# A change to a kernel

A Trainium2 kernel in raw Bass. Each change is traced through the code before it is run; then its result is given, and at the end why.

## The inputs

From the reference program:

~~~python
D_MODEL = 1024
BATCH = 1
SEQ = 512
DEPTH = 2
N_MIXERS = 2
N_META = 16
N_HEADS = 8
HEAD_DIM = D_MODEL // (2 * N_HEADS)
V_DIM = 2 * HEAD_DIM
CONV_WIDTH = 3
CONV_GROUPS = 8
D_FF = 4 * D_MODEL
Q_BLOCK = 128
RMS_EPS = 1e-6
N_ATTN_LAYERS = (DEPTH + 1) // 2
N_CONV_LAYERS = DEPTH // 2
DEPTH_2 = 1
CHUNK = 64
D_MIX = D_MODEL
D_POOL = D_MIX // 2
POOL_WINDOWS = (2, 4, 8, 16)
N_POOL_GROUPS = len(POOL_WINDOWS)
POOL_GROUP = D_POOL // N_POOL_GROUPS
D_RWKV = D_MIX - D_POOL
RWKV_HEAD = 64
N_RWKV_HEADS = D_RWKV // RWKV_HEAD
DECAY_LORA = 64
AAA_LORA = 64
D_SHIFT = 3 * D_RWKV + DECAY_LORA + AAA_LORA
D_IN = 2 * D_POOL + D_SHIFT + D_RWKV
NORM_EPS = 1e-6
GN_EPS = 64e-5
_drawn_inputs = setup_inputs
def setup_inputs(seed=0):
    out = dict(first_inputs(seed))
    for name, value in second_inputs(seed + 1).items():
        if name != "x":
            out[name + "_2"] = value
    return out
def setup_inputs(seed=0):
    import zlib
    import numpy as np
    out = dict(_drawn_inputs(seed))
    spreads = {}
    factors = {'pool_scale_2': 7.931,
     'a0_2': 6.386,
     'k_k_2': 21.71,
     'k_a_2': 3.415,
     'gn_gain_2': 6.109,
     'gn_bias_2': 28.195}
    for name, (base, spread) in spreads.items():
        noise = np.random.default_rng([zlib.crc32(name.encode()), seed]).standard_normal(out[name].shape)
        drawn = base * np.exp(spread * noise) if base else spread * noise
        out[name] = __import__('jax').numpy.asarray(drawn.astype(out[name].dtype))
    for name, factor in factors.items():
        out[name] = (out[name] * factor).astype(out[name].dtype)
    return out
~~~

## The kernel

This version passes the check below. Parts that the changes do not touch are left out, as marked.

~~~python
from contextlib import ExitStack
import math
import numpy as np
import concourse.bass as bass
from concourse import mybir
F32 = mybir.dt.float32
F32R = mybir.dt.float32r
ACT = mybir.ActivationFunctionType
ALU = mybir.AluOpType
P = 128
D = 1024
KT = D // P
# ... lines 13 to 24 left out
BANK = 512
# ... lines 26 to 31 left out
C_IDENT, C_ONES, C_DIST = 0, P, 2 * P
# ... lines 33 to 36 left out
C_END = C_PFIX + 4 * 16
HD = 64
CH = 64
SUB = 16
NCH = SEQ // CH
PAIRS = 4
# ... lines 43 to 82 left out
def half_added(j, half):
    return j + 1 + (HELD - 1 if half else 0)
def held(cols, j, half):
    w = cols[1] - cols[0]
    first = SPLIT - cols[0]
    if half is None:
        return [(j, 0, 0, w)] if w <= BANK else [(j, 0, 0, first), ((6, 7, 4, 5)[j], 0, first, w)]
    if half == 0:
        return [(j, 0, 0, first)]
    return [(j, first, first, w)] if w <= BANK else [((6, 7, 4, 5)[j], 0, first, w)]
def program(nc, xT, vecs, consts, mats, weights, out):
    NBLK = weights.shape[0]
    with ExitStack() as whole:
        def sb(name, shape, dt=F32, ctx=whole):
            return ctx.enter_context(nc.sbuf_tensor(name, shape, dt))
        def sem(name):
            return whole.enter_context(nc.semaphore(name))
        hres = sb("hres", [P, KT, TOK])
        vec = sb("vec", [P, V_END])
        con = sb("con", [P, C_END])
        raw = sb("raw", [P, 2, D])
        whi = sb("whi", [P, 4, D], F32R)
        wlo = sb("wlo", [P, 4, D], F32R)
        sq = sb("sq", [P, 2, TOK])
# ... lines 107 to 112 stand in the diff
        warm = sb("warm", [P, 1])
        mat = sb("mat", [P, 2 * SEQ])
        first = ExitStack()
        xh = sb("xh", [P, KT, TOK], F32R, first)
        xl = sb("xl", [P, KT, TOK], F32R, first)
        NW = NEED[1] - NEED[0]
        ah = [sb("ah0", [P, KT, NW], F32R, first)]
        al = [sb("al0", [P, KT, NW], F32R, first)]
        with ExitStack() as attn:
            qT, kT, vT = (sb(n, [P, 2, TOK], F32, attn) for n in ("qT", "kT", "vT"))
            o_all = sb("o_all", [P, 2, 5, P], F32, attn)
            biasT = sb("biasT", [P, 2, TOK], F32, attn)
            negs = sb("negs", [P, 2, 2, TOK], F32, attn)
            prob = sb("prob", [P, 2, 2, TOK], F32, attn)
            aT = sb("aT", [P, 2, 5, P], F32, attn)
            vtok = sb("vtok", [P, 2, 5, P], F32, attn)
            o_sc = sb("o_sc", [P, 2, 5, P], F32, attn)
            o_sq = sb("o_sq", [P, P], F32, attn)
            nmax = sb("nmax", [P, 2, 40], F32, attn)
            den = sb("den", [P, 2, 40], F32, attn)
            rden = sb("rden", [P, 2, 40], F32, attn)
            coef = sb("coef", [P, 40], F32, attn)
            oss = sb("oss", [P, 40], F32, attn)
            orms = sb("orms", [P, 40], F32, attn)
# ... lines 137 to 147 left out
        with ExitStack() as tri:
# ... lines 149 to 152 left out
            DL = [mats_of(f"DL{x}") for x in range(2)]
            Dm, Ya, Yb, Zb = (mats_of(n) for n in ("Dm", "Ya", "Yb", "Zb"))
            PB2, PB4 = (mats_of(n, 2, 2, 4, CH) for n in ("PB2", "PB4"))
# ... lines 156 to 159 left out
        x2l = sb("x2l", [P, KT, SEQ], F32R, second)
        sg, av, cs, Gp, Gt, Gi, k2 = (sb(n, [P, SEQ], F32, second) for n in ("sg", "av", "cs", "Gp", "Gt", "Gi", "k2"))
        kn, tw = acc[:, 0:SEQ], con[0:HD, C_DIST:C_DIST + SEQ]
# ... lines 163 to 165 left out
        BK = sb("BK", [P, PAIRS, NCH, 2, CH], F32, second)
        bonus = sb("bonus", [P, PAIRS, SEQ], F32, second)
        g_end = sb("g_end", [P, PAIRS, NCH], F32, second)
# ... lines 169 to 187 left out
        x_hi = sem("x_hi"); x_ready = sem("x_ready")
# ... lines 189 to 209 left out
        def S(name):
            if name not in sems:
                sems[name] = sem(name)
            return sems[name]
        def bank(n):
            return (G[0][:, 0:BANK], G[0][:, BANK:], G[1][:, 0:BANK], G[1][:, BANK:], ST[:, 0:BANK], ST[:, BANK:],
                    PO[:], PV[:])[n]
        def squared_row(k, cols, half):
            return m[:, k, tokens(cols, half, cols[0])]
        def chunks(ap):
            return ap.rearrange("p (c t) -> p c t", t=CH)
        def col(v, p):
            return vec[:, v + p:v + p + 1]
        HALF = [slice(0, 4), slice(4, 8)]
        ROW = [slice(0, HD), slice(HD, P)]
        B_IN2, B_O2 = 192, 217
        ident = con[:, C_IDENT:C_IDENT + P]
        ones = con[:, C_ONES:C_ONES + P]
# ... lines 228 to 248 left out
        def squared_tile(c, j, s4):
            return sq[:, s4 % 2] if c == 0 and j in (2, 3) else t1[:, s4 % 2]
# ... lines 251 to 259 left out
            return META + P * i
        def score_start(i):
            return BANK - span(i) // 2 if span(i) > BANK else BANK
        TURNS = 3 * HEADS + 3
        def tiles(s):
            h, r = divmod(s - 2, 3)
            if not 0 <= h < HEADS:
                return []
            return [5 * h + i for i in ((0, 1), (2, 3), (4,))[r]]
        def qkv_acc(s):
            return G[s % 2 if s < 3 else 0]
        def meta_bank(i):
            return (PV, P) if i == 4 else (PO, 3 * P)
        def turned_head(s):
            h = HEADS - 1 if s == TURNS - 1 else (s - 7) // 3
            return h if (s % 3 == 1 and 0 <= h < HEADS - 1) or s == TURNS - 1 else None
        Z_SLOT = [0] + [i + p for p in range(PAIRS) for i in (1, 5, 9)]
        def feature_step(j):
            p, i = divmod(j - 2, 5)
            return (p, i) if j >= 2 and p < PAIRS else (None, None)
        START = [("gram", 0), ("gram", 1), ("lm", 0), ("lm", 1)]
        CHAIN = [("u", 0)] + [(n, c + d) for c in range(NCH - 1) for n, d in (("s", 0), ("u", 1))]
        NORM = ("y", "sq", "var", "sd", "rs", "sp", "gn", "bo", "ga")
        TAIL = CHAIN + [(n, 0) for n in NORM]
# ... lines 284 to 292 stand in the diff
            steps = [(system_, 0, *t) for t in START]
            for p in range(PAIRS):
                for word in PERIOD:
                    if word in tails:
                        q = p - 2 if word in LATE else p - 1
                        if q >= 0:
                            steps.append((tail_, q, *tails[word]))
                    elif word in starts:
                        if p + 1 < PAIRS:
                            steps.append((system_, p + 1, *starts[word]))
                    else:
                        steps.append((system_, p, word[:-1], int(word[-1])))
                    if p == 0 and word in MIXES:
                        steps.append((mix_, MIXES[word], "mix", 0))
            closing = {("u", 1): "bo", ("u", 2): "ga"}
            other = [(tail_, PAIRS - 2, "gn", 0)]
            for t in TAIL:
                other.append((tail_, PAIRS - 1, *t))
                if t in closing:
                    other.append((tail_, PAIRS - 2, closing[t], 0))
            ends, n = [], 0
            for i, t in enumerate(other):
                ends.append(t)
                more = min(n + (4 if i == 0 else 1 if i < len(other) - 11 else 2), O2_EARLY)
# ... lines 317 to 321 left out
        def alpha(p, x, c):
            return z[ROW[x], 1 + p, 1 + CH * c:1 + CH * c + CH]
        def rcv(p, x, c):
            return z[ROW[x], 5 + p, 1 + CH * c:1 + CH * c + CH]
# ... lines 326 to 329 left out
        def _(sp):
# ... lines 331 to 337 left out
            sp.dma_start(con[:, 0:C_DIST], consts[:, 0:C_DIST]).then_inc(con_loaded, 16)
# ... lines 339 to 342 left out
            sp.dma_start(con[:, C_DIST:C_BLK], consts[:, C_DIST:C_BLK]).then_inc(dist_loaded, 16)
            sp.dma_start(con[:, C_BLK:], consts[:, C_BLK:]).then_inc(con2_loaded, 16)
# ... lines 345 to 360 left out
        def _(pool):
# ... lines 362 to 376 left out
            pool.wait_ge(S("BK_ready"), 4 * PAIRS)
# ... lines 378 to 380 left out
            for g, w in enumerate(POOL_W):
                src = zu[:, g]
                for i in range(g + 1):
# ... lines 384 to 387 left out
                    nc.gpsimd.tensor_tensor(dst[:, PAD:], src[:, PAD:], src[:, PAD - sh:PAD + SEQ - sh], ALU.add)\
# ... lines 389 to 392 left out
                fix = con[:, C_PFIX + 16 * g:C_PFIX + 16 * g + 16]
# ... lines 394 to 407 left out
        def _(act):
            def split(b, s):
                if isinstance(b, int):
                    if b >= NBLK:
                        return
                    act.wait_ge(w_loaded[s % 2], 16 * (b // 2 + 1))
                    if b >= 4:
                        act.wait_ge(block_done, b - 3)
                nc.scalar.activation(whi[:, s], raw[:, s % 2], ACT.Copy).then_inc(hi_ready, 1)
            def step(b0, n, evac=None):
                def body(b, j, s):
                    if isinstance(b, int):
                        split(b + HELD, s)
# ... lines 421 to 443 left out
            def post_squares(b0, i, cols, layer, n):
                s = 2 * i + 2
                new = b0 + KT
                for j in range(KT - HELD):
                    split(b0 + j + HELD, j)
# ... lines 449 to 477 left out
                split(new, 0)
# ... lines 479 to 482 left out
                split(new + 1, 1)
# ... lines 484 to 486 left out
                split(new + 2, 2)
# ... lines 488 to 490 left out
                split(new + 3, 3)
# ... lines 492 to 503 left out
            def mlp(layer, cols, i, pre):
                b0 = B_MLP[layer]
                w = cols[1] - cols[0]
                for c in range(FF_CHUNKS + 1):
                    if c < FF_CHUNKS:
                        f = 5 * layer + c + 1
                        def up(b, j, s4):
                            act.wait_ge(tile_out, b + 1)
                            nc.scalar.activation(tile(ah[f % 2], j, slice(0, w)), squared_tile(c, j, s4)[:, 0:w], ACT.Square)\
                                .then_inc(a_hi, 1)
                            act.wait_ge(a_ready, j + (8 * f - 1))
                            nc.scalar.activation(act2[:, s4 % 2, 0:w], squared_tile(c, j, s4)[:, 0:w], ACT.Square)\
                                .then_inc(sqr_ready, 1)
                        if c == 0:
                            for j in range(8):
                                split(b0 + UP[c] + j + HELD, j % 4)
# ... lines 520 to 529 left out
            for k in range(KT):
                act.wait_ge(h_loaded[k], 16)
                nc.scalar.activation(xh[:, k], hres[:, k], ACT.Copy, scale=gain(0, 0, k)).then_inc(x_hi, 1)
                if k == 0:
                    split(0, 0)
                if k % 2:
                    nc.scalar.activation(first_square(k - 1), hres[:, k - 1], ACT.Square).then_inc(sq_ready, 1)
            split(1, 1)
# ... lines 538 to 540 left out
            split(2, 2)
# ... lines 542 to 584 left out
            for s in range(TURNS):
# ... lines 586 to 614 left out
                if s < 24:
                    split(s + 3, (s + 3) % 4)
# ... lines 617 to 621 left out
                if s % 3 == 1 and s < 24:
# ... lines 623 to 626 left out
                    nc.scalar.activation(biasT[:, h % 2], con[:, C_DIST:C_DIST + TOK], ACT.Copy, scale=slope)\
# ... lines 628 to 630 left out
            split(B_AO + 3, 3)
            post_squares(B_AO, 0, NEED, 0, 2)
            mlp(0, NEED, 1, (1, 0))
            for j in range(KT):
                for r in range(3):
                    b = B_CI + 3 * j + r
                    split(b + HELD, b % 4)
# ... lines 638 to 641 left out
            for j in range(25):
                split(B_IN2 + j + HELD, (B_IN2 + j) % 4)
                p, i = feature_step(j)
                if j == 1:
                    act.wait_ge(S("shifted"), 1)
                    nc.scalar.activation(tw[:], z[0:HD, 0, 1:], ACT.Tanh).then_inc(S("tanh_ready"), 1)
# ... lines 648 to 654 left out
                    act.wait_ge(S("shifted"), 3 * p + 2)
                    if p:
                        act.wait_ge(S("kk_ready"), p)
                    nc.scalar.activation(kn[:], z[:, 1 + p, 1:], ACT.Square, scale=col(V_KK, p)).then_inc(S("ksq_ready"), 1)
                if i == 1:
                    act.wait_ge(S("knorm_sum"), p + 1)
                    nc.scalar.activation(kn[:], bank(6), ACT.Sqrt).then_inc(S("kn_ready"), 1)
                    act.wait_ge(S("cp_ready"), p + 1)
                    nc.scalar.activation(Gt[:], cs[:], ACT.Exp, scale=-DECAY).then_inc(S("Gt_ready"), 1)
                    nc.scalar.activation(Gi[:], cs[:], ACT.Exp, scale=DECAY).then_inc(S("Gi_ready"), 1)
                    nc.scalar.activation(Gp[:], Gp[:], ACT.Exp, scale=-DECAY).then_inc(S("Gp_ready"), 1)
                for n in {20: range(4), 21: (4,), 22: (5,), 23: (6,), 24: (7,)}.get(j, ()):
                    act.wait_ge(tile_out, B_IN2 + 18 + n)
                    nc.scalar.activation(gate[:, n], gate[:, n], ACT.Silu).then_inc(S("gate_ready"), 1)
            def copy_out(need, n, done, dst, src):
                act.wait_ge(S(need), n)
                nc.scalar.activation(dst, src, ACT.Copy).then_inc(S(done), 1)
            def system(p, name, g):
                n2 = 2 * p + g + 1
                if name == "turn":
                    act.wait_ge(S("rv_turned"), p + 1)
                    for x in range(2):
                        nc.scalar.activation(UV[p % 2][x][ROW[1 - x]], chunks(bank(0))[ROW[1 - x]], ACT.Copy)\
# ... lines 678 to 689 stand in the diff
                    copy_out("td_ready", n2, "td_out", PB2[:, g, 0], chunks(bank(4 + g)[:, 0:4 * CH]))
                    if g == 1:
                        copy_out("w_ready", p + 1, "w_out", Wm, chunks(bank(0)))
                elif name == "ht":
                    copy_out("ht_ready", n2, "ht_out", B8[:, HALF[g]], chunks(bank(4 + g)[:, 0:4 * CH]))
                elif name == "q":
                    copy_out("q_ready", p + 1, "q_out", BK[:, p, :, 0, :], chunks(bank(4)))
                elif name == "pt":
                    copy_out("pt_ready", p + 1, "pt_out", BK[:, p, :, 1, :], chunks(bank(5)))
            def tail(p, name, c):
                if name == "sq":
                    act.wait_ge(S("y_ready"), p + 1)
                    nc.scalar.activation(gn_sq, bank(7), ACT.Square).then_inc(S("ysq_ready"), 1)
                    nc.scalar.activation(gn_y, bank(7), ACT.Copy).then_inc(S("yt_out"), 1)
                elif name == "u" and 0 < c < NCH - 1:
                    act.wait_ge(S("s_out"), (NCH - 1) * p + c)
                    nc.scalar.activation(Sg[:], state(p, c), ACT.Copy, scale=g_end[:, p, c:c + 1]).then_inc(S("sg_out"), 1)
                elif name == "sd":
                    act.wait_ge(S("gn_sum"), p + 1)
                    nc.scalar.activation(gn_root, bank(6)[:, 0:8], ACT.Sqrt, scale=1.0 / HD, bias=eps_t[:, 1:2])\
                        .then_inc(S("sd_ready"), 1)
            def last_high(k):
                if k < 4:
# ... lines 713 to 717 left out
            for steps in (STEPS, ENDS):
                for kind, n, name, g in steps:
                    if kind == system_:
                        system(n, name, g)
                        if n == PAIRS - 1 and name in ("z2", "q", "pt"):
                            last_high({"z2": g, "q": 2, "pt": 3}[name])
                    elif kind == tail_:
                        tail(n, name, g)
                        if n == PAIRS - 1 and name == "u" and g in HIGH:
                            last_high(HIGH[g])
                    elif kind == out_ and n % KT == KT - 1:
                        b = B_O2 + n // KT + 4
                        split(b, b % 4)
# ... lines 731 to 744 left out
        def _(dve):
# ... lines 746 to 756 left out
            def add_square(i, j, cols, half=None):
# ... lines 758 to 761 left out
                else:
                    dve.wait_ge(psq_added, POST_ADD * i + half_added(j, half) - 1)
                    nc.vector.tensor_tensor(acc[:, c], acc[:, c], sq[:, j % 2, c], ALU.add).then_inc(psq_added, 1)
            def tile_to_m(j, acc_of, c, pos, before, count):
# ... lines 766 to 768 left out
                else:
                    dve.wait_ge(tile_out, j + (before + 1))
                    nc.vector.tensor_tensor(mt, acc_of[:, pos], mt, ALU.add).then_inc(count, 1)
# ... lines 772 to 780 left out
            def last_tiles(i, b0, cols, before, norm, pre):
# ... lines 782 to 794 left out
                def residual(k, half):
                    c = tokens(cols, half)
                    dve.wait_ge(t1_ready, 2 * KT * i + KT * half + k + 1)
                    nc.vector.tensor_tensor(hres[:, k, c], hres[:, k, c], m[:, k, tokens(cols, half, cols[0])], ALU.add)\
# ... lines 799 to 847 left out
            def mlp(layer, cols, s):
# ... lines 849 to 851 left out
                for c in range(FF_CHUNKS):
                    if c < FF_CHUNKS:
                        f = 5 * layer + c + 1
                        n0 = 32 * layer + 8 * c
                        def low(j, s4):
                            dve.wait_ge(a_hi, j + (8 * f + 1))
                            dve.wait_ge(sqr_ready, j + (n0 + 1))
                            nc.vector.tensor_tensor(tile(al[f % 2], j, slice(0, w)), act2[:, s4 % 2, 0:w],
                                                    tile(ah[f % 2], j, slice(0, w)).bitcast(F32), ALU.subtract)\
                                .then_inc(a_ready, 1)
                        def evict(b, j, s4):
# ... lines 863 to 865 left out
                            pieces = [(G[s4 % 2][:, pos], slice(0, w))]
                            if c == 0:
                                pieces = held_tile(j, s4, cols)
                            for ps, o in pieces:
                                last = nc.vector.scalar_tensor_tensor(squared_tile(c, j, s4)[:, o], ps, 0.0,
# ... lines 871 to 873 left out
                        def up(b, j, s4):
                            evict(b, j, s4)
                            low(j, s4)
# ... lines 877 to 905 left out
            for a in range(2):
                nc.vector.tensor_tensor_reduce(lamt[:, a, :], lam[:, a, 0, :], lam[:, a, 1, :], 1.0, 0.0, ALU.mult,
                                               ALU.add, lamd[:, a:a + 1]).then_inc(lam_prod, 1)
# ... lines 909 to 925 left out
            def differences(t):
# ... lines 927 to 934 left out
                nc.vector.scalar_tensor_tensor(prob[0:rows, t % 2, 1, 0:w], prob[0:rows, t % 2, 1, 0:w],
                                               coef[0:rows, t:t + 1], prob[0:rows, t % 2, 0, 0:w],
                                               ALU.mult, ALU.add).then_inc(a_done, 1)
# ... lines 938 to 941 left out
            for s in range(TURNS):
                cur = tiles(s)
                if s == 2:
                    dve.wait_ge(lam_exp, 1)
                    nc.vector.tensor_scalar(lamd[:, 4:5], lamd[:, 3:4], lamd[:, 2:3], -LAM_INIT, ALU.subtract, ALU.add)\
# ... lines 947 to 950 left out
                for n in cur:
                    h, i = divmod(n, 5)
                    q0, rows = queries(i)
                    w = span(i)
                    sh = META + P * 3 - q0
                    dve.wait_ge(bias_ready, h + 1)
                    for c in range(2):
# ... lines 958 to 960 left out
                        nc.vector.tensor_tensor_reduce(negs[0:rows, n % 2, c, 0:w], (G[1], ST)[c][0:rows, score_start(i):score_start(i) + w],
                                                       biasT[0:rows, h % 2, sh:sh + w], -1.0, 3e38, ALU.add, ALU.min,
# ... lines 963 to 996 left out
            for j in range(KT):
# ... lines 998 to 1007 left out
                for i in (1, 2):
                    nc.vector.scalar_tensor_tensor(y, gated[:, i:i + SEQ], taps[i], y, ALU.mult, ALU.add)\
# ... lines 1010 to 1032 left out
            for j in range(25):
# ... lines 1034 to 1036 left out
                if 1 <= j <= 13:
# ... lines 1038 to 1045 left out
                    nc.vector.scalar_tensor_tensor(zi[:, 1:], t1[:, i % 2, PAD:], col(V_MU, Z_SLOT[i]), zi[:, 1:], ALU.mult,
                                                   ALU.add).then_inc(S("shifted"), 1)
                p, i = feature_step(j)
                if i == 2 and p or j == 4 + 5 * PAIRS:
# ... lines 1050 to 1055 left out
                if i == 1:
                    dve.wait_ge(S("sg_ready"), p + 1)
                    nc.vector.tensor_tensor_scan(cs[:], con[:, C_RESET:C_RESET + SEQ], sgs[p % 2], 0.0, ALU.mult, ALU.add)\
# ... lines 1059 to 1067 left out
                    nc.vector.scalar_tensor_tensor(k2[:], sgs[p % 2], 1.0, zk, ALU.add, ALU.mult).then_inc(S("k2_ready"), 1)
# ... lines 1069 to 1086 left out
                elif i == 4:
                    nc.vector.tensor_copy(g_end[:, p], chunks(Gt[:])[:, :, CH - 1]).then_inc(S("end_ready"), 1)
                    if p == PAIRS - 1:
                        for x in range(2):
                            eye = con[ROW[x], C_IDENT + HD * x:C_IDENT + HD * x + HD]
                            nc.vector.tensor_scalar(cen[ROW[x]], eye, 1.0 / HD, None, ALU.subtract)\
# ... lines 1093 to 1096 left out
                    for x in range(2):
                        r = ROW[x]
                        nc.vector.tensor_tensor(BK[r, p, :, x, :], chunks(avs[p % 2][r]), chunks(Gi[r]), ALU.mult)\
                            .then_inc(S("BK_ready"), 1)
                        nc.vector.tensor_tensor(BK[r, p, :, 1 - x, :], chunks(k2[r]), chunks(Gi[r]), ALU.mult)\
                            .then_inc(S("BK_ready"), 1)
            def mask(c0):
                return con[:, c0:c0 + CH].unsqueeze(1).to_broadcast([P, 4, CH])
            def system(p, name, k):
                n2 = 2 * p + k + 1
                def add_out(need, dst, base, based, done):
                    dve.wait_ge(S(need), n2)
                    dve.wait_ge(S(based), n2)
                    nc.vector.tensor_tensor(dst, chunks(bank(4 + k)[:, 0:4 * CH]), base[:, HALF[k]], ALU.add)\
                        .then_inc(S(done), 1)
                if name == "gram":
                    dve.wait_ge(S("gram_ready"), n2)
                    for x in range(2):
                        r = ROW[x]
                        gram = bank(2 * (1 - x) + k).rearrange("p (c t) -> p c t", t=2 * CH)
                        nc.vector.tensor_tensor(MR[p % 2][x][:, HALF[k]], gram[:, :, CH:], mask(C_MR), ALU.mult)\
                            .then_inc(S("gram_out"), 1)
                        nc.vector.tensor_tensor(DL[x][:, HALF[k]], gram[:, :, 0:CH], mask(C_MDL + CH * x), ALU.mult)\
                            .then_inc(S("gram_out"), 1)
                        nc.vector.tensor_tensor(ET[r, HALF[k], :], gram[r, :, 0:CH], mask(C_ME)[r], ALU.mult)\
                            .then_inc(S("gram_out"), 1)
                elif name == "lm":
                    dve.wait_ge(S("lm_ready"), n2)
                    nc.vector.tensor_tensor(Dm[:, HALF[k]], chunks(bank(4 + k)[:, 0:4 * CH]), mask(C_MD), ALU.mult)\
                        .then_inc(S("D_out"), 1)
                elif name == "turn":
                    dve.wait_ge(S("gram_out"), 12 * (p + 1))
                    for x in range(2):
# ... lines 1130 to 1138 stand in the diff
                    add_out("y4_ready", Yb[:, HALF[k]], Ya, "y3_out", "y4_out")
                elif name == "z1":
                    add_out("z1_ready", Ya[:, HALF[k]], Yb, "y4_out", "z1_out")
                elif name == "z2":
                    add_out("z2_ready", Zb[:, HALF[k]], Yb, "y4_out", "z2_out")
                elif name == "z3":
                    add_out("z3_ready", Ya[:, HALF[k]], Yb, "y4_out", "z3_out")
            def tail(p, name, c):
                U = UV[p % 2]
                if name == "u":
                    if c == 0:
                        dve.wait_ge(S("q_out"), p + 1)
                        for x in range(2):
                            nc.vector.tensor_copy(U[x][ROW[x], 0, :], BK[ROW[x], p, 0, 0, :]).then_inc(S("u_out"), 1)
                        return
                    dve.wait_ge(S("u_ready"), (NCH - 1) * p + c)
                    for x in range(2):
                        nc.vector.tensor_tensor(U[x][ROW[x], c, :], bank(6)[ROW[x], 0:CH], BK[ROW[x], p, c, 0, :], ALU.add)\
                            .then_inc(S("u_out"), 1)
                elif name == "s":
                    end = g_end[:, p, c:c + 1]
                    dve.wait_ge(S("s_ready"), (NCH - 1) * p + c + 1)
                    if c == 0:
                        nc.vector.tensor_scalar(state(p, 1), bank(6)[:, CH:2 * CH], end, None, ALU.mult)\
                            .then_inc(S("s_out"), 1)
                    else:
                        dve.wait_ge(S("sg_out"), (NCH - 2) * p + c)
                        nc.vector.scalar_tensor_tensor(state(p, c + 1), bank(6)[:, CH:2 * CH], end, Sg[:], ALU.mult, ALU.add)\
                            .then_inc(S("s_out"), 1)
                elif name == "rs":
                    dve.wait_ge(S("sd_ready"), p + 1)
                    nc.vector.reciprocal(gn_rstd, gn_root).then_inc(S("rs_ready"), 1)
                elif name == "gn":
                    dve.wait_ge(S("yt_out"), p + 1)
                    dve.wait_ge(S("gn_spread"), p + 1)
                    nc.vector.scalar_tensor_tensor(gn_c, gn_y, col(V_GG, p), bank(6), ALU.mult, ALU.mult)\
                        .then_inc(S("yn_ready"), 1)
                elif name == "bo":
                    dve.wait_ge(S("yn_ready"), p + 1)
                    nc.vector.scalar_tensor_tensor(gn_c, gn_c, col(V_GB, p), bonus[:, p], ALU.add, ALU.add)\
                        .then_inc(S("yw_ready"), 1)
                elif name == "ga":
                    dve.wait_ge(S("yw_ready"), p + 1)
                    dve.wait_ge(S("gate_ready"), 5 + p)
                    nc.vector.tensor_tensor(z[:, 5 + p, 1:], gn_c, gate[:, 4 + p], ALU.mult).then_inc(S("yb_ready"), 1)
            def last_low(k):
                src = zu[:, k, PAD:] if k < 4 else z[:, 1 + k, 1:]
                dve.wait_ge(x_hi, x_base(5) + k + 1)
                nc.vector.tensor_tensor(x2l[:, k, :], src, x2h[:, k, :].bitcast(F32), ALU.subtract)\
                    .then_inc(x_ready, 1)
            for steps in (STEPS, ENDS):
                for kind, n, name, g in steps:
                    if kind == system_:
                        system(n, name, g)
                        if n == PAIRS - 1 and name == "q":
# ... lines 1194 to 1205 stand in the diff
                        dve.wait_ge(S("gate_ready"), n + 1)
                        nc.vector.scalar_tensor_tensor(zu[:, n, PAD:], bank(6 + n % 2), col(V_POOL, n), gate[:, n], ALU.mult,
                                                       ALU.mult).then_inc(S("ya_ready"), 1)
            last_low(KT - 1)
            for j in range(KT):
                if j < OPEN:
                    dve.wait_ge(S("sum_ready"), j + 1)
                else:
                    dve.wait_ge(block_done, B_O2 + j + 1)
                nc.vector.tensor_tensor(hres[:, j, META:], bank(j), hres[:, j, META:], ALU.add).then_inc(tile_out, 1)
                if j >= 1:
                    add_square(4, j - 1, OUT)
            dve.wait_ge(rms_ready, stat_count(9))
            nc.vector.reciprocal(rstd[:, 1, 0:4], rms[:, 0:4]).then_inc(rstd_ready, 1)
            dve.wait_ge(S("rstd_spread"), 1)
            for k in ALONE:
                nc.vector.scalar_tensor_tensor(hres[:, k, META:], hres[:, k, META:], col(V_FG, k), G[0][:, BANK:], ALU.mult,
                                               ALU.mult).then_inc(S("out_ready"), 1)
        @block.tensor
        def _(pe):
            def first_sums(g):
                pe.wait_ge(sq_ready, 2 * g + 2)
                pe.wait_ge(odd_ready, 2 * g + 2)
# ... lines 1229 to 1391 left out
            def scores(n):
                h, i = divmod(n, 5)
                q0, rows = queries(i)
# ... lines 1395 to 1404 left out
                split = BANK - score_start(i)
                for k0, k1, p0 in [(0, split, BANK - split), (split, w, BANK)] if split else [(0, w, BANK)]:
                    for c in range(2):
                        f = slice(64 * c, 64 * c + 64)
                        last = nc.tensor.matmul((G[1], ST)[c][0:rows, p0:p0 + k1 - k0], qT[f, h % 2, q0:q0 + rows],
# ... lines 1410 to 1446 left out
            def turn_head(h, s):
                pe.wait_ge(osc_ready, 5 * (h + 1))
                pe.wait_ge(negs_ready, 10 * HEADS if s >= TURNS - 2 else 2 * tiles(s)[0])
                for i in range(5):
                    q0, rows = queries(i)
                    p0 = q0 + BANK - SPLIT
# ... lines 1453 to 1589 left out
            blk = con[:, C_BLK:C_BLK + P]
            pe.wait_ge(con2_loaded, 16)
            pe.wait_ge(mat_loaded, 16)
            def mm(out_, lhsT, rhs, start=True, stop=True):
                return nc.tensor.matmul(out_, lhsT, rhs, start=start, stop=stop)
            for j in range(25):
# ... lines 1596 to 1606 left out
                if i == 0:
# ... lines 1608 to 1613 left out
                    mm(bank(4), mat[0:HD, ps], tw[:]).then_inc(S("ww_ready"), 1)
                    mm(bank(5), mat[HD:P, ps], z[HD:P, 0, 1:]).then_inc(S("aa_ready"), 1)
                elif i == 1:
# ... lines 1617 to 1619 left out
                    mm(bank(6), blk, kn[:]).then_inc(S("knorm_sum"), 1)
                if i == 1 and p or j == 3 + 5 * PAIRS:
# ... lines 1622 to 1625 left out
                    mm(bank(7), blk, sgs[q % 2]).then_inc(S("bonus_sum"), 1)
            def both(out_, lhsT, rhs, g):
                for c in range(4 * g, 4 * g + 4):
                    for x in range(2):
                        last = mm(out_(x, c), lhsT(x, c), rhs(x, c))
                return last
            def eye(x, c):
                return con[ROW[x], C_IDENT + HD * x:C_IDENT + HD * x + HD]
            def at4(b):
                return lambda x, c: bank(b + c // 4)[ROW[x], CH * (c % 4):CH * (c % 4) + CH]
            def at8(b, swap=False):
                return lambda x, c: bank(b)[ROW[1 - x if swap else x], CH * c:CH * c + CH]
            def of(t):
                return lambda x, c: t[ROW[x], c, :]
            def kind_of(t, kind):
                return lambda x, c: t[ROW[x], c // 4, kind, c % 4, :]
            def system(p, name, g):
                n2 = 2 * p + g + 1
                DT = lambda x, c: DL[x][ROW[x], c, :]
                LakT = lambda x, c: DL[x][ROW[1 - x], c, :]
                al = lambda x, c: alpha(p, x, c)
                halves = range(2)
                if name == "gram":
                    if p == 0 and g == 0:
                        pe.wait_ge(S("BK_ready"), 4 * PAIRS + 2)
                        pe.wait_ge(tile_out, B_IN2 + 25)
                    elif p:
                        pe.wait_ge(S(("w_out", "bk_out")[g]), (1 + g) * p)
                    for c in range(4 * g, 4 * g + 4):
                        for x in range(2):
                            last = mm(bank(2 * (1 - x) + g)[:, 2 * CH * (c % 4):2 * CH * (c % 4 + 1)]
                                      .rearrange("p (k t) -> p k t", t=CH), BK[ROW[x], p, c].rearrange("p k t -> p (k t)"),
                                      z[ROW[x], 1 + p:6 + p:4, 1 + CH * c:1 + CH * c + CH])
                    last.then_inc(S("gram_ready"), 1)
                elif name == "lm":
                    if p:
                        pe.wait_ge(S(("q_out", "pt_out")[g]), p)
                    both(at4(4), al, lambda x, c: BK[ROW[x], p, c, x, :], g).then_inc(S("lm_ready"), 1)
                elif name == "turn":
                    pe.wait_ge(S("gram_out"), 12 * p + 12)
                    pe.wait_ge(S("bonus_ready"), PAIRS)
                    for c in range(NCH):
                        for x in range(2):
                            v = mm(at8(0, True)(x, c), z[ROW[x], 9 + p, 1 + CH * c:1 + CH * c + CH], cen[ROW[x]])
                        for x in range(2):
                            a = mm(at8(1)(x, c), al(x, c), eye(x, c))
                    v.then_inc(S("rv_turned"), 1)
                    a.then_inc(S("at_turned"), 1)
                elif name == "D2":
# ... lines 1675 to 1685 stand in the diff
                    for c in range(NCH):
                        for x in range(2):
                            last = nc.tensor.transpose(bank(x)[:, CH * c:CH * c + CH],
# ... lines 1689 to 1701 stand in the diff
                elif name == "y3":
                    pe.wait_ge(S("d4_out"), n2)
                    pe.wait_ge(S("y2_out"), n2)
                    both(at4(4), kind_of(PB4, 0), of(Yb), g).then_inc(S("y3_ready"), 1)
                elif name == "y4":
                    pe.wait_ge(S("y3_out"), n2)
                    pe.wait_ge(S("d8_out"), n2)
                    both(at4(4), of(B8), of(Ya), g).then_inc(S("y4_ready"), 1)
                elif name == "td":
                    pe.wait_ge(S("bk_out"), 2 * p + 1)
                    pe.wait_ge(S("y4_out"), n2)
                    for c in range(4 * g, 4 * g + 4):
                        for x in range(2):
                            t = mm(at4(4)(x, c), of(Yb)(x, c), eye(x, c))
                        for x in range(2):
                            w = mm(at8(0)(x, c), LakT(x, c), UV[p % 2][x][ROW[1 - x], c, :])
                    t.then_inc(S("td_ready"), 1)
                    if g == 1:
                        w.then_inc(S("w_ready"), 1)
                elif name == "ht":
                    pe.wait_ge(S("td_out"), n2)
                    both(at4(4), of(ET), kind_of(PB2, 0), g).then_inc(S("ht_ready"), 1)
                elif name in ("z1", "z2", "z3"):
                    need, src = {"z1": ("ht_out", Yb), "z2": ("z1_out", Ya), "z3": ("z2_out", Zb)}[name]
                    pe.wait_ge(S(need), n2)
                    both(at4(4), of(B8), of(src), g).then_inc(S(name + "_ready"), 1)
                elif name == "q":
                    pe.wait_ge(S("z3_out"), 2 * p + 2)
                    pe.wait_ge(S("w_out"), p + 1)
                    for h in halves:
                        last = both(at8(4), of(Ya), of(Wm), h)
                    last.then_inc(S("q_ready"), 1)
                elif name == "pt":
                    pe.wait_ge(S("bk_out"), 2 * p + 2)
                    for h in halves:
                        last = both(at8(5), of(at_), of(Ya), h)
                    last.then_inc(S("pt_ready"), 1)
            def from_state(p, c):
                for x in range(2):
                    mm(at8(7)(x, c), state(p, c)[ROW[x]], rcv(p, x, c), stop=False)
            def from_chunk(p, c):
                for x in range(2):
                    last = mm(at8(7)(x, c), UV[p % 2][x][:, c, :], MR[p % 2][x][:, c, :], start=c == 0)
                return last
            def tail(p, name, c):
                U = UV[p % 2]
                if name == "u" and c:
# ... lines 1749 to 1751 left out
                    for x in range(2):
                        last = mm(bank(6)[ROW[x], 0:CH], BK[ROW[x], p, c, 1, :], state(p, c)[ROW[x]])
                    last.then_inc(S("u_ready"), 1)
                    from_state(p, c)
                elif name == "s":
# ... lines 1757 to 1759 left out
                    for x in range(2):
                        last = mm(bank(6)[ROW[x], CH:2 * CH], BKt[p % 2][x][:, c, :], U[x][:, c, :])
# ... lines 1762 to 1768 left out
                elif name == "var":
                    pe.wait_ge(S("ysq_ready"), p + 1)
                    for t in range(4):
                        last = mm(bank(6)[:, 2 * t:2 * t + 2], gn_sq[:, P * t:P * t + P], con[:, C_BLK:C_BLK + P:HD])
                    last.then_inc(S("gn_sum"), 1)
                elif name == "sp":
                    pe.wait_ge(S("rs_ready"), p + 1)
                    for t in range(4):
                        for x in range(2):
                            rs = gn_rstd[:, 2 * t + x:2 * t + x + 1].to_broadcast([P, HD])
                            last = mm(bank(6)[ROW[x], P * t:P * t + P], rs, ident)
                    last.then_inc(S("gn_spread"), 1)
            def last_tile(i):
# ... lines 1782 to 1786 left out
                if (o, k) == (0, 0):
                    pe.wait_ge(S("q_out"), PAIRS)
                    pe.wait_ge(S("pt_out"), PAIRS)
                if (o, k) == (OPEN, 0):
                    pe.wait_ge(S("yn_ready"), PAIRS)
                w, ws = (B_O2 + i // KT) % 4, slice(P * (i % KT), P * (i % KT) + P)
                for q, (wt, xt) in enumerate(((whi, x2h), (whi, x2l), (wlo, x2h))):
                    last = mm(bank(o), wt[:, w, ws], xt[:, k, :], k == 0 and q == 0, k == KT - 1 and q == 2)
# ... lines 1795 to 1798 left out
            for steps in (STEPS, ENDS):
                for kind, n, name, g in steps:
                    if kind == system_:
                        system(n, name, g)
                    elif kind == tail_:
                        tail(n, name, g)
                    elif kind == out_:
                        last_tile(n)
                    else:
# ... lines 1808 to 1810 left out
                        mm(bank(6 + n % 2), mat[:, SEQ + P * n:SEQ + P * n + P], (Gt, Gi, cs, Gp)[n][:])\
# ... lines 1812 to 1815 left out
            for t in range(4):
                mm(G[0][:, t:t + 1], acc[:, P * t:P * t + P], ones[:, 0:1], t == 0, False)
            pe.wait_ge(psq_ready, POST_SQ * 4 + half_square(KT - 1, None))
            for t in range(4):
                last = mm(G[0][:, t:t + 1], sq[:, 1, P * t:P * t + P], ones[:, 0:1], False, t == 3)
            last.then_inc(post_sum, 1)
            pe.wait_ge(rstd_ready, stat_count(9))
            for b in (1, 2):
                for t in range(4):
                    last = mm(bank(b)[:, P * t:P * t + P], rstd[:, 1, t:t + 1].to_broadcast([P, P]), ident)
# ... lines 1826 to 1831 left out
def kernel(**inputs):
# ... lines 1833 to 1847 left out
    heads = np.kron(np.eye(2), np.ones((HD, HD)))
# ... lines 1849 to 1856 left out
    consts = np.concatenate([np.eye(P), np.ones((P, P)), dist, heads, mdl, twice(i <= j), twice(strict & ~near),
# ... lines 1858 to 1870 left out
    w += [w2[[20, *(i + p for p in range(PAIRS) for i in (12, 8, 16)), *range(0, 8), *range(21, 25)]]]
    last = weight_blocks(a["w_out_2"][0])
    last = np.stack([last[o, :, k * P:k * P + P] for o, k in O2_TILES])
# ... lines 1874 to 1877 left out
    for name, v in (("xT", xT), ("vecs", vecs), ("consts", consts), ("mats", mats), ("weights", weights)):
        arrays[name + "_dram"] = v
        args.append(nc.dram_tensor(name + "_dram", v.shape, F32, kind="ExternalInput").ap())
    args.append(nc.dram_tensor("out_dram", (D, SEQ), F32, kind="ExternalOutput").ap())
# ... lines 1882 to 1884 left out
~~~

## The check

Each version is built for the chip and then run in the instruction-level simulator with its race detector on. The run must end, and the outputs must be finite and agree with the reference within bounds. A version can fail by a data race, a semaphore race, a deadlock, NaN or inf, wrong values, a read of memory that it has not written, or a refusal by the build. The simulator fills memory that was never written with NaN and refuses most reads of bytes that still belong to an earlier tile.

## Change 1, to the kernel above

~~~diff
--- before.py
+++ after.py
@@ -107,6 +107,7 @@
         acc = sb("acc", [P, TOK])
         rms = sb("rms", [P, TOK])
         cen = sb("cen", [P, HD])
+        Yx = sb("Yx", [P, 4, CH])
         rstd = sb("rstd", [P, 2, TOK])
         t1 = sb("t1", [P, 2, TOK])
         eps_t = sb("eps_t", [P, 2])
@@ -284,9 +285,9 @@
         HIGH, LOW = {1: 4, 2: 5, 4: 6}, {3: 4, 4: 5, 6: 6}
         MIXES = {"ht1": 0, "z10": 1, "z11": 2, "z20": 3}
         LATE = ("gn0", "bo0", "ga0")
-        PERIOD = ("u0 gn0 D20 D21 s0 turn0 u1 bo0 D40 s1 y20 u2 D41 s2 y21 u3 D80 ga0 y30 D81 s3 y31 u4 bk0 s4 "
-                  "y40 u5 y41 td0 s5 td1 u6 ht0 s6 ht1 u7 z10 z11 y0 sq0 z20 z21 z30 z31 gram0 q0 var0 sd0 rs0 "
-                  "gram1 lm0 pt0 sp0 lm1").split()
+        PERIOD = ("u0 D20 gn0 s0 turn0 u1 D40 y20 s1 bk0 u2 D80 s2 D81 u3 y30 s3 y31 u4 y40 y41 s4 td0 bo0 u5 "
+                  "td1 ht0 ga0 s5 ht1 u6 z10 s6 z11 u7 z20 z21 y0 sq0 z30 z31 gram0 q0 gram1 pt0 var0 sd0 rs0 "
+                  "lm0 lm1 sp0").split()
         def woven():
             tails = {n + str(g): (n, g) for n, g in TAIL}
             starts = {n + str(g): (n, g) for n, g in START}
@@ -678,12 +679,14 @@
                             .then_inc(S("vt_out"), 1)
                     copy_out("at_turned", p + 1, "at_out", at_, chunks(bank(1)))
                 elif name == "D2":
-                    copy_out("d2_ready", n2, "d2_out", PB2[:, g].rearrange("p k c t -> p (k c t)"), bank(2 + g))
+                    for h in range(2):
+                        copy_out("d2_ready", p + 1, "d2_out", PB2[:, h].rearrange("p k c t -> p (k c t)"), bank(2 + h))
                 elif name == "bk":
                     for x in range(2):
                         copy_out("bk_turned", p + 1, "bk_out", BKt[p % 2][x][:], chunks(bank(x)))
                 elif name == "D4":
-                    copy_out("d4_ready", n2, "d4_out", PB4[:, g].rearrange("p k c t -> p (k c t)"), bank(2 + g))
+                    for h in range(2):
+                        copy_out("d4_ready", p + 1, "d4_out", PB4[:, h].rearrange("p k c t -> p (k c t)"), bank(2 + h))
                 elif name == "D8":
                     copy_out("d8_ready", n2, "d8_out", B8[:, HALF[g]], chunks(bank(2 + g)[:, 0:4 * CH]))
                 elif name == "td":
@@ -1130,9 +1133,16 @@
                         r = ROW[x]
                         eye = con[r, C_IDENT + HD * x:C_IDENT + HD * x + HD].unsqueeze(1).to_broadcast([HD, NCH, CH])
                         nc.vector.tensor_tensor(Ya[r], DL[x][r], eye, ALU.add).then_inc(S("y1_out"), 1)
+                    for x in range(2):
+                        r = ROW[x]
+                        eye = con[r, C_IDENT + HD * x:C_IDENT + HD * x + HD].unsqueeze(1).to_broadcast([HD, 4, CH])
+                        nc.vector.tensor_tensor(Yx[ROW[1 - x]], DL[x][r, HALF[1]], eye, ALU.add).then_inc(S("y1_out"), 1)
                 elif name == "y2":
-                    dve.wait_ge(S("y1_out"), 2 * (p + 1))
-                    add_out("y2_ready", Yb[:, HALF[k]], Ya, "D_out", "y2_out")
+                    dve.wait_ge(S("y1_out"), 4 * (p + 1))
+                    dve.wait_ge(S("y2_ready"), p + 1)
+                    for h in range(2):
+                        nc.vector.tensor_tensor(Yb[:, HALF[h]], chunks(bank(4 + h)[:, 0:4 * CH]), Ya[:, HALF[h]], ALU.add)\
+                            .then_inc(S("y2_out"), 1)
                 elif name == "y3":
                     add_out("y3_ready", Ya[:, HALF[k]], Yb, "y2_out", "y3_out")
                 elif name == "y4":
@@ -1194,12 +1204,11 @@
                             last_low(0)
                             last_low(1)
                         elif n == PAIRS - 1 and name == "pt":
+                            last_low(2)
                             last_low(3)
                     elif kind == tail_:
                         tail(n, name, g)
-                        if n == PAIRS - 2 and name == "rs":
-                            last_low(2)
-                        elif n == PAIRS - 1 and name == "u" and g in LOW:
+                        if n == PAIRS - 1 and name == "u" and g in LOW:
                             last_low(LOW[g])
                     elif kind == mix_:
                         dve.wait_ge(S("mix_ready"), n + 1)
@@ -1675,11 +1684,15 @@
                     if p == 0 and g == 0:
                         pe.wait_ge(S("bonus_ready"), PAIRS)
                         keep_busy(bank(7), 7)
-                    pe.wait_ge(S("gram_out"), 12 * p + 6 * (g + 1))
-                    pe.wait_ge(S("D_out"), n2)
-                    both(lambda x, c: bank(2 + g)[ROW[x], CH * (c % 4):CH * (c % 4) + CH], DT, of(Dm), g)
-                    both(lambda x, c: bank(2 + g)[ROW[x], CH * (4 + c % 4):CH * (5 + c % 4)], of(Dm), DT, g)\
-                        .then_inc(S("d2_ready"), 1)
+                    pe.wait_ge(S("gram_out"), 12 * p + 12)
+                    pe.wait_ge(S("D_out"), 2 * p + 2)
+                    for c in range(4):
+                        for kind, lhsT, rhs in ((0, DT, of(Dm)), (1, of(Dm), DT)):
+                            for h in halves:
+                                for x in range(2):
+                                    last = mm(bank(2 + h)[ROW[x ^ h], CH * (4 * kind + c):CH * (4 * kind + c) + CH],
+                                              lhsT(x, c + 4 * h), rhs(x, c + 4 * h))
+                    last.then_inc(S("d2_ready"), 1)
                 elif name == "bk":
                     pe.wait_ge(S("vt_out"), 2 * (p + 1))
                     pe.wait_ge(S("at_out"), p + 1)
@@ -1689,13 +1702,23 @@
                                                        BK[ROW[x], p, c].rearrange("p k t -> p (k t)"), eye(x, c))
                     last.then_inc(S("bk_turned"), 1)
                 elif name == "D4":
-                    pe.wait_ge(S("d2_out"), n2)
-                    both(lambda x, c: bank(2 + g)[ROW[x], CH * (c % 4):CH * (c % 4) + CH], kind_of(PB2, 1), kind_of(PB2, 0), g)
-                    both(lambda x, c: bank(2 + g)[ROW[x], CH * (4 + c % 4):CH * (5 + c % 4)], kind_of(PB2, 0),
-                         kind_of(PB2, 1), g).then_inc(S("d4_ready"), 1)
+                    pe.wait_ge(S("d2_out"), 2 * p + 2)
+                    for c in range(4):
+                        for kind in range(2):
+                            for h in halves:
+                                for x in range(2):
+                                    r = ROW[x ^ h]
+                                    last = mm(bank(2 + h)[ROW[x], CH * (4 * kind + c):CH * (4 * kind + c) + CH],
+                                              PB2[r, h, 1 - kind, c, :], PB2[r, h, kind, c, :])
+                    last.then_inc(S("d4_ready"), 1)
                 elif name == "y2":
-                    pe.wait_ge(S("y1_out"), 2 * (p + 1))
-                    both(at4(4), kind_of(PB2, 0), of(Ya), g).then_inc(S("y2_ready"), 1)
+                    pe.wait_ge(S("y1_out"), 4 * (p + 1))
+                    for c in range(4):
+                        for h in halves:
+                            for x in range(2):
+                                last = mm(bank(4 + h)[ROW[x], CH * c:CH * c + CH], PB2[ROW[x ^ h], h, 0, c, :],
+                                          Yx[ROW[1 - x], c, :] if h else Ya[ROW[x], c, :])
+                    last.then_inc(S("y2_ready"), 1)
                 elif name == "D8":
                     pe.wait_ge(S("d4_out"), n2)
                     both(at4(2), kind_of(PB4, 1), kind_of(PB4, 0), g).then_inc(S("d8_ready"), 1)
~~~

### Trace

1. The diff, in order.
 - Allocation: a new SBUF buffer `Yx` [P, 4, CH], fp32, 1024 bytes per partition.
 - `PERIOD`: `D21`, `D41` and `y21` are gone, and `bk0`, `bo0`, `ga0`, `gram1`, `pt0`, `var0`, `lm0` and others move.
 - ACT `D2`/`D4`: one step copies banks 2 and 3 into `PB2`/`PB4` and waits for `p + 1`.
 - DVE `turn`: two more adds write `Yx` and increment `y1_out`. DVE `y2`: both halves in one step, from banks 4 and 5.
 - DVE `last_low(2)` moves from the `rs` step to the `pt` step.
 - PE `D2`, `D4`, `y2`: both halves in one step, with row halves crossed for h = 1, and one increment each.

2. Does the new word list still name every step? The tail words u0..u7, s0..s6, y0, sq0, var0, sd0, rs0, sp0, gn0, bo0 and ga0 are all there once. The start words gram0, gram1, lm0 and lm1 are there. System words are D20, turn0, D40, y20, bk0, D80/81, y30/31, y40/41, td0/1, ht0/1, z10..z31, q0, pt0. The mix words ht1, z10, z11 and z20 remain. The list is complete.

3. Are the crossed halves consistent? In D2 with h = 1 and x = 0, `bank(2 + h)[ROW[x ^ h]...]` is bank 3, rows 64..127, fed by `DL[0][0:64, c + 4]` and `Dm[0:64, c + 4]`. So `PB2[ROW[1-x], 1]` holds group x. D4 reads `r = ROW[x ^ h]`, which for x = 0, h = 1 is rows 64..127, and writes `bank(3)[ROW[x]]`, rows 0..63. `PB4` is back in the plain layout that `kind_of(PB4, ...)` reads in D8 and y3. Kind order: the old D4 used lhsT kind 1 and rhs kind 0 for output 0; the new one uses `1 - kind` and `kind`, the same pairing. D2 kinds are also as before.

4. y2, h = 1, x = 0: lhsT is `PB2[64:128, 1, 0, c]`, group 0. The moving operand is `Yx[ROW[1 - x], c]`, rows 64..127, written in `turn` from `DL[0][0:64, HALF[1]]` plus the group 0 identity block. That equals `Ya[0:64, 4 + c]`. The product lands at `bank(5)[0:64]`, and DVE adds `Ya[:, HALF[1]]`. Both matmul operands start on the same partition, and values match the old y2. The later `ht` reads `kind_of(PB2, 0)`; by then `td` has rewritten `PB2[:, g, 0]` from bank 4 + g in the plain layout, so the crossing does not leak.

5. Could the crossed row tiles collide in PSUM? The Trainium skill (PSUM) says two row tiles of one tiling mode writing one bank and quadrant at once collide. In D2, bank 2 rows 0..63 come only from row tile 0 and rows 64..127 only from row tile 64. In bank 3 rows 64..127 come only from tile 0 and rows 0..63 only from tile 64. D4 and y2 keep a single source per bank and quadrant too. D8 g = 1 changes the source for bank 3, but waits for `d4_out` 2p+2, after D4 has been read. y3 g = 1 on bank 5 waits for `y2_out` 2p+2. Each matmul is its own start/stop group, so cleared written-bits harm nothing.

6. Counts. `d2_ready` rises by 1 per p; ACT waits for 1, 2, 3, 4 and adds 2 to `d2_out`; D4 waits for 2, 4, 6, 8. `d4_ready` is alike. y3 and D8 with g = 0 need `d4_out` 2p+1, met by the h = 0 copy, exactly the half they use. `y1_out` rises by 4 per p; both waits are 4(p+1). `y2_ready` is p+1, `y2_out` +2; y3 g = 0 waits for 2p+1, half 0. DVE no longer waits for `D_out` in y2; the `y1_out` wait covers its own reads of `Ya`.

7. Can D2 overwrite unread banks? The last content of banks 2 and 3 is gram, and `gram_out` 12p+12 covers all six reads of each half. `D_out` 2p+2 covers both `Dm` halves and the reads of banks 4 and 5 that y2 later overwrites. y2 reads PB2 after D4 on PE has waited for `d2_out` 2p+2.

8. Buffer reuse across p. `Yx` is rewritten at turn of p+1; DVE had waited for `y2_ready` of p, the last reader. `Ya` at turn of p+1 follows PE's `pt` of p: DVE first passed `lm_ready` for lm1, which PE issues after pt (`pt0 ... lm0 lm1`), and matmuls complete in order. `PB2` at D2 of p+1 follows ht of p through `d2_ready`. `DL`, `ET` and `MR` at gram0 follow td, ht and y0 on PE. lm0 overwrites bank 4 after `q_out`, lm1 bank 5 after `pt_out`. Closed.

9. The earlier `bk0`: PE waits for `vt_out` and `at_out`, from ACT's turn copies, which stand before. `BKt[p % 2]` was last read by the s steps of tail p-2, one period earlier on PE, and `bk_turned` orders ACT behind them. td's w product reuses bank 0 after `bk_out` 2p+1. gram0 and gram1 reuse banks 0..3 after `w_out`/`bk_out`; PE also saw `d8_out` in y4.

10. Deadlock? Period p: PE u0, D20, s0, turn0, u1, D40, y20, s1, bk0. ACT has D20 before its turn, so `d2_out` arrives. DVE does turn0 before u1, then y20 before s1; PE issues y20 after D40 and before s1. y2 needs only `y1_out` from turn0. ACT at u1 waits for s0's `s_out`, already ahead on DVE. Middle words y30, y31, y40, td and ht stay in dependency order on all three. No cycle appears among the printed waits.

11. Late tails: gn0 for q = p-2 still precedes s0 and u1, so the read of bank 6 stays before its overwrite in step order. The exact PE guard is in lines left out (1749 to 1768). bo0 and ga0 now run after td0 and ht0. DVE ga precedes DVE u6 and u7, so the following y and sq, which need the chain, come after the reads of `gn_c`. For p = 3 they finish q = 1 before `ENDS`; q = 2 is closed there as before.

12. var0 and sp0 write bank 6 after u7, waiting for `ysq_ready` and `rs_ready`; order is kept. `last_low` order on DVE: q gives 0, 1; pt gives 2, 3. ACT raises `x_hi` in order z2, z2, q, pt, so `x_base(5)` + 3 and + 4 arrive. Leaving `last_low(2)` at rs would have put it after 3; the move keeps `x_ready` in order 0, 1, 2, 3.

13. Is the new DVE add legal? The inputs `DL[x][r, ...]` and `eye` start in the same quadrant, and only the output starts at the other half. The Trainium skill's hang clause (VectorE) concerns two SBUF inputs in different quadrants, so it is not met. Shapes are [64, 4, 64] throughout. The SBUF sum cannot be formed; growth is 1 KiB.

14. Weighing: no fault was found. The riskiest access is y2's read of `Yx[ROW[1 - x], c]` against crossed `PB2`; `pe.wait_ge(S("y1_out"), 4 * (p + 1))` and the layout match of steps 3 and 4 close it. What remains is unseen tail guards and the 1 KiB of space. The forecast is a pass.

Verdict before the run: it passes the check (chance of passing: 87 in 100).

### Result

The version passed the check. It also gave the right result on a Trainium2 chip.

## Why change 1 passed

A near version failed with a data race:

~~~text
RaceCondition: Single-core race (core 0)
READ(x2l) without proper synchronization with prior op WRITE(x2l) which is DVE instruction #1286, but this READ is only synchronized with DVE instructions through #1285.
Prior Instruction I-6261 : DVE TensorTensor wait:S[x_hi]>=75 out=[dt.float32r@x2l_set+1024:[[4096, 128], [1, 512]]] in=[dt.float32@zu_set+1072:[[2112, 128], [1, 512]], dt.float32@x2h_set+1024:[[4096, 128], [1, 512]]] op=AluOpType.subtract  update:S[x_ready]++1
[cut]
~~~

From that version to this one:

~~~diff
--- before.py
+++ after.py
@@ -1205,10 +1205,9 @@
                             last_low(1)
                         elif n == PAIRS - 1 and name == "pt":
+                            last_low(2)
                             last_low(3)
                     elif kind == tail_:
                         tail(n, name, g)
-                        if n == PAIRS - 2 and name == "rs":
-                            last_low(2)
-                        elif n == PAIRS - 1 and name == "u" and g in LOW:
+                        if n == PAIRS - 1 and name == "u" and g in LOW:
                             last_low(LOW[g])
                     elif kind == mix_:
~~~

The easiest break was the order of the `x_ready` increments. `last_low(k)` writes `x2l[:, k, :]` and adds one, so the count names a tile only if DVE runs k in order.

The old `PERIOD` had `rs0` before `pt0`, which made `last_low(2)` at `PAIRS - 2` `rs` precede `last_low(3)` at `pt`. The new one has `pt0 var0 sd0 rs0`. In the last period `pt` belongs to pair 3 and `rs` to pair 2, so leaving `last_low(2)` at `rs` gives 0, 1, 3, 2. The third increment then announces tile 3 while tile 2 may be unwritten.

The near run shows this. Its write `x2l_set+1024` is k = 2, since each k has 512 elements. `zu_set+1072` is 2 × 528 + 16, and `x_hi` >= 75 is `x_base(5) + 3`. The reader is synchronized through DVE #1285 and the write is #1286. The message does not name the reading instruction; likely it is `last_tile`'s matmul on `x2l[:, k, :]`, whose wait is left out.

This version calls `last_low(2)` immediately before `last_low(3)` under `pt`. ACT raises `x_hi` for 2 at `q` and for 3 at `pt`, so both waits are met. The deciding rule, that a count fixes a tile only if increments keep tile order, rests on the printed increments and the message; that the reader counts `x_ready` is inferred, since its wait is left out.

The trace in hindsight. Step 12 decided it: it placed `last_low` as 0, 1 at `q` and 2, 3 at `pt`, and said that leaving 2 at `rs` "would have put it after 3". The near run confirms exactly that. Step 14 named the `Yx` read as riskiest, while the near version's race was in the `x_ready` order. Step 12 rests on a left-out wait in `last_tile`, and step 11 says its bank 6 guard is left out. The simulator pass settles for the simulator the doubts over that guard and the crossed `PB2` values. The chip run separately gave the right result.

To carry over. When a schedule word list is reordered, recheck every side action hooked to a word and incrementing a shared counter: its increments must still come in the order in which the reader counts tiles.
